# A change to a kernel

A Trainium2 kernel in raw Bass. Each change is traced through the code before it is run; then its result is given, and at the end why.

## The inputs

From the reference program:

~~~python
D_MODEL = 1024
BATCH = 1
SEQ = 256
DEPTH = 1
DEC_BATCH = 8
DEC_SEQ = 1
PAST_LEN = 2048
PAGE_SIZE = 128
POOL_WIDTH = D_MODEL // 2
POOL_GROUPS = 4
POOL_GROUP_DIM = POOL_WIDTH // POOL_GROUPS
POOL_WINDOWS = (2, 4, 8, 16)
POOL_HIST = max(POOL_WINDOWS) - 1
MLSTM_WIDTH = D_MODEL - POOL_WIDTH
MLSTM_HEADS = 4
HEAD_DIM = MLSTM_WIDTH // MLSTM_HEADS
CHUNK = 128
MIX_WIDTH = POOL_WIDTH + MLSTM_WIDTH
IN_COLS = POOL_WIDTH + 4 * MLSTM_WIDTH + 2 * MLSTM_HEADS
N_EXPERTS = 32
TOP_K = 4
D_FF = D_MODEL
SWIGLU_ALPHA = 1.702
SWIGLU_LIMIT = 7.0
MOE_BLOCK = 128
PLE_DIM = 256
DN_ALPHA = (2 * DEPTH) ** 0.25
DN_BETA = (8 * DEPTH) ** -0.25
LN_EPS = 1e-5
F32 = jnp.float32
kernel_name = 'hybrid_pool_mlstm_moe_deepnorm_step'
_drawn_inputs = setup_inputs
def setup_inputs(seed: int = 0) -> dict:
    key = jax.random.key(seed)
    ks = jax.random.split(key, 27)
    def nrm(k, shape, s):
        return s * jax.random.normal(k, shape, F32)
    H, dh = MLSTM_HEADS, HEAD_DIM
    return {
        'x_prompt': nrm(ks[0], (BATCH, SEQ, D_MODEL), 1.0),
        'x_sample': nrm(ks[1], (DEC_BATCH, DEC_SEQ, D_MODEL), 1.0),
        'state_pool': nrm(ks[2], (DEPTH, DEC_BATCH, POOL_HIST, POOL_WIDTH), 1.0),
        'state_mlstm_C': nrm(ks[3], (DEPTH, DEC_BATCH, H, dh, dh), 0.1),
        'state_mlstm_n': nrm(ks[4], (DEPTH, DEC_BATCH, H, dh), 0.1),
        'state_mlstm_m': nrm(ks[5], (DEPTH, DEC_BATCH, H), 0.5),
        'p_prompt': nrm(ks[6], (DEPTH, BATCH, SEQ, PLE_DIM), 1.0),
        'p_sample': nrm(ks[7], (DEPTH, DEC_BATCH, DEC_SEQ, PLE_DIM), 1.0),
        'w_in': nrm(ks[8], (DEPTH, D_MODEL, IN_COLS), D_MODEL ** -0.5),
        'b_i': nrm(ks[9], (DEPTH, H), 0.1),
        'b_f': jax.random.uniform(ks[10], (DEPTH, H), F32, 3.0, 6.0),
        'w_pool': nrm(ks[11], (DEPTH, POOL_GROUPS, POOL_GROUP_DIM, POOL_GROUP_DIM), POOL_GROUP_DIM ** -0.5),
        'pool_scale': 1.0 + nrm(ks[12], (DEPTH, POOL_WIDTH), 0.1),
        'mh_g': 1.0 + nrm(ks[13], (DEPTH, MLSTM_WIDTH), 0.1),
        'w_out': nrm(ks[14], (DEPTH, MIX_WIDTH, D_MODEL), DN_BETA * MIX_WIDTH ** -0.5),
        'ln1_g': 1.0 + nrm(ks[15], (DEPTH, D_MODEL), 0.1),
        'ln1_b': nrm(ks[16], (DEPTH, D_MODEL), 0.02),
        'w_router': nrm(ks[17], (DEPTH, D_MODEL, N_EXPERTS), D_MODEL ** -0.5),
        'b_router': nrm(ks[18], (DEPTH, N_EXPERTS), 0.01),
        'w_mlp1': nrm(ks[19], (DEPTH, N_EXPERTS, D_MODEL, 2 * D_FF), D_MODEL ** -0.5),
        'b_mlp1': nrm(ks[20], (DEPTH, N_EXPERTS, 2 * D_FF), 0.02),
        'w_mlp2': nrm(ks[21], (DEPTH, N_EXPERTS, D_FF, D_MODEL), DN_BETA * D_FF ** -0.5),
        'b_mlp2': nrm(ks[22], (DEPTH, N_EXPERTS, D_MODEL), 0.02),
        'ln2_g': 1.0 + nrm(ks[23], (DEPTH, D_MODEL), 0.1),
        'ln2_b': nrm(ks[24], (DEPTH, D_MODEL), 0.02),
        'w_ple': nrm(ks[25], (DEPTH, PLE_DIM, D_MODEL), DN_BETA * PLE_DIM ** -0.5),
        'w_ple_gate': nrm(ks[26], (DEPTH, D_MODEL, D_MODEL), D_MODEL ** -0.5),
    }
def setup_inputs(seed=0):
    import zlib
    import numpy as np
    out = dict(_drawn_inputs(seed))
    spreads = {}
    factors = {'b_router': 3.347, 'b_mlp1': 8.0, 'b_mlp2': 6.29, 'ln2_b': 2.974}
    for name, (base, spread) in spreads.items():
        noise = np.random.default_rng([zlib.crc32(name.encode()), seed]).standard_normal(out[name].shape)
        drawn = base * np.exp(spread * noise) if base else spread * noise
        out[name] = __import__('jax').numpy.asarray(drawn.astype(out[name].dtype))
    for name, factor in factors.items():
        out[name] = (out[name] * factor).astype(out[name].dtype)
    return out
~~~

## The kernel

This version passes the check below. Parts that the changes do not touch are left out, as marked.

~~~python
from contextlib import ExitStack
import numpy as np
import concourse.bass as bass
from concourse import mybir
F32 = mybir.dt.float32
BF16 = mybir.dt.bfloat16
I32 = mybir.dt.int32
U32 = mybir.dt.uint32
ALU = mybir.AluOpType
ACT = mybir.ActivationFunctionType
AX = mybir.AxisListType
P = 128
D = 1024
KD = D // P
SEQ = 256
SAMPLES = 8
# ... lines 17 to 24 left out
EXPERTS = 32
# ... lines 26 to 28 left out
BLOCK = 64
PASSES = -(-TOK // BLOCK)
STEP = 4
TABLE = PASSES * EXPERTS + 2 * STEP
# ... lines 33 to 38 left out
SLOTS = 16
SLOT = 2048
UNITS = 12
# ... lines 42 to 47 left out
C_ID, C_CAUSAL, C_BEFORE, C_ONES, C_SLOT = 0, 128, 256, 384, 512
# ... lines 49 to 81 left out
def build(nc, consts, x_prompt, x_sample, state_pool, state_C, state_n, state_m, p_prompt, p_sample,
# ... lines 83 to 86 left out
    with ExitStack() as ctx:
# ... lines 88 to 90 left out
        def sem(name):
            if name not in sems:
                sems[name] = ctx.enter_context(nc.semaphore(name))
            return sems[name]
        ctx.enter_context(nc.allow_non_contiguous_dma(reason="gate columns and small states"))
        ring = sb("ring", [P, SLOTS, SLOT])
        cst = sb("cst", [P, C_END])
        xreg = sb("xreg", [P, 3 * D + 8])
        lnreg = sb("lnreg", [P, 2 * D + 8])
        late = [sb("late", [P, SLOT])[:, :], lnreg[:, 0:SLOT]]
# ... lines 101 to 110 left out
        hist_mix = sb("hist_mix", [P, D])
# ... lines 112 to 119 left out
        bank = [ctx.enter_context(nc.psum_tensor(f"bank{b}", [P, 512], F32)) for b in range(8)]
# ... lines 121 to 129 left out
        ident = cst[:, C_ID:C_ID + P]
        ones = cst[:, C_ONES:C_ONES + P]
        eps = cst[:, C_EPS:C_EPS + 1]
        xtok = xreg[:, 0:3 * D].rearrange("p (c d) -> p c d", c=3)
# ... lines 134 to 199 left out
        moe = proj[:, :, :].rearrange("p t n -> p (t n)")
        off = [0]
        def part(n):
            off[0] += n
            return moe[:, off[0] - n:off[0]]
        late.append(part(SLOT))
        pos_table = part(3 * TABLE).rearrange("p (c n) -> p c n", c=3)
# ... lines 207 to 211 left out
        routing_at = off[0]
        logits = part(3 * EXPERTS).rearrange("p (c e) -> p c e", c=3)
        row_term = part(3 * EXPERTS).rearrange("p (c e) -> p c e", c=3)
        weight = part(3 * EXPERTS).rearrange("p (c e) -> p c e", c=3)
        top = part(3 * 8).rearrange("p (c k) -> p c k", c=3)
        peak = part(3)
        idx4 = part(4)
        gsum = part(4)
        gate_sum = part(6).rearrange("p (c k) -> p c k", c=3)
        oh4 = part(TOPK * EXPERTS).rearrange("p (k e) -> p k e", k=TOPK)
# ... lines 222 to 228 stand in the diff
        lin = part(256)
# ... lines 230 to 246 stand in the diff
        sample_sum = hist_mix[:, 512:768]
        onehot16 = sb("onehot16", [3 * 32, BLOCK], BF16)[:, :]
# ... lines 249 to 255 left out
        total = xT[:, :, :].rearrange("p k n -> p (k n)")[:, 0:2 * D].rearrange("p (c d) -> p c d", c=2)
# ... lines 257 to 270 left out
        def unit_weights(e, u):
            if u < 8:
                rows_ = w_mlp1[0, e, (u - u % 2) * P:(u - u % 2 + 2) * P, :].rearrange("(p a) f -> p a f", a=2)
# ... lines 274 to 277 left out
        def pair_place(slot):
            return ring[:, slot:slot + 2, :].rearrange("p s f -> p (s f)")
        def gate_out(c):
            return ring[:, 10 + c, 0:D]
        def final(c, n):
            return total[0:n, c, :] if c < 2 else xtok[0:n, 2, :]
        LAST_BANKS = {0: (bank[7], bank[4]), 1: (bank[2], bank[3]), 2: (bank[5], bank[0])}
# ... lines 285 to 291 stand in the diff
        def slot_of(body_unit):
            return (FIRST + body_unit) % SLOTS
# ... lines 294 to 296 left out
        before = [2 if s < 4 else 1 if s < 10 else 0 for s in range(SLOTS)]
        @block.sync
        def _(sp):
            for c in (0, 1, 2):
                t0, n = CHUNKS[c]
                src = x_prompt[0, t0:t0 + n, :] if c < 2 else x_sample[:, 0, :]
                sp.dma_start(xtok[0:n, c, :], src).then_inc(sem(f"x_in{c}"), 16)
# ... lines 304 to 317 left out
            sp.wait_ge(sem("pool_chain"), 1)
# ... lines 319 to 328 left out
            for g in range(3):
                rows_ = slice(g * EXPERTS, (g + 1) * EXPERTS)
                sp.dma_start(bsrc[rows_, 0:2 * FF], b_mlp1[0]).then_inc(sem("bias_in"), 16)
                sp.dma_start(bsrc[rows_, 2 * FF:3 * FF], b_mlp2[0]).then_inc(sem("bias_in"), 16)
# ... lines 333 to 367 left out
            def load_late(u):
                sp.dma_start(late[u], unit_weights(EXPERTS - 2 * STEP, u)).then_inc(sem("late_in"), 16)
# ... lines 370 to 375 left out
            for c in range(2):
                sp.dma_start(xtok[:, c, :], x_prompt[0, c * P:(c + 1) * P, :]).then_inc(sem("x_again"), 16)
            sp.wait_ge(sem("rest_cleared"), 1)
            sp.dma_start(xtok[0:SAMPLES, 2, :], x_sample[:, 0, :]).then_inc(sem("x_again"), 16)
            sp.wait_ge(sem("tile_ps"), 20)
            load_next(4)
# ... lines 382 to 407 stand in the diff
            def load_body(e, done, closing=0):
# ... lines 409 to 414 stand in the diff
                        sp.wait_ge(sem("units_used"), done + (n - SLOTS + 2))
                        sp.dma_start(ring[:, slot_of(n + 1), :], unit_weights(e, u + 1)).then_inc(sem(f"slot{slot_of(n)}"), 16)
                        continue
                    sp.wait_ge(sem("units_used"), done + (n - SLOTS + 2))
                    if single:
                        for a in range(2):
                            s = slot_of(n + a)
                            sp.dma_start(ring[:, s, :], unit_weights(e + j, u + a)).then_inc(sem(f"slot{s}"), 16)
# ... lines 423 to 429 left out
            npass = sp.value_load(extra[0:1, 0:1], min_val=0, max_val=PASSES - 1) + 1
            with sp.If(npass > 1):
                with sp.Fori(1, npass) as b:
                    load_body(last - STEP, b * (EXPERTS * UNITS) - 2 * STEP * UNITS)
                    load_body(last, b * (EXPERTS * UNITS) - STEP * UNITS)
                    with sp.Fori(0, bodies - 2) as i:
                        load_body(i * STEP, b * (EXPERTS * UNITS) + i * (STEP * UNITS))
            sp.nop()
            used = npass * (EXPERTS * UNITS)
            load_body(last - STEP, used - 2 * STEP * UNITS, 1)
            load_body(last, used - STEP * UNITS, 2)
            def wait_slot(s):
# ... lines 442 to 449 stand in the diff
                    wait_slot(9)
                sp.dma_start(ring[:, 6 + i, :].rearrange("p (k n) -> p k n", k=2),
# ... lines 452 to 469 left out
        def _(pe):
            pe.wait_ge(sem("pool_chain"), 2)
# ... lines 472 to 565 left out
            def sample_rows(i):
# ... lines 567 to 571 left out
                pe.transpose(bank[6][0:STATES, i * HD:(i + 1) * HD], scol[:, i, :], ident).then_inc(sem("srow_ps"), 1)
# ... lines 573 to 627 left out
            pe.matmul(bank[7][:, EXPERTS:2 * EXPERTS], ones[0:1, :], brout[:, :], start=False, stop=True)\
              .then_inc(sem("wsum_ps"), 1)
# ... lines 630 to 661 left out
            def router(c, done):
                t0, n = CHUNKS[c]
                pe.wait_ge(sem("x1T_done"), done)
# ... lines 665 to 684 left out
            pe.transpose(bank[7][0:STATES, 0:P], scq, ident).then_inc(sem("scq_ps"), 1)
# ... lines 686 to 691 left out
            for h in range(HEADS):
                pe.transpose(bank[4][:, h * P:(h + 1) * P], CT[:, h, 0:HD], ident)
            pe.transpose(bank[3][0:HEADS, 0:P], CT[:, :, HD], ident).then_inc(sem("cfin_ps"), 1)
            pe.wait_ge(sem("sample_heads"), 2)
# ... lines 696 to 707 stand in the diff
                w = ring[:, k // 2, :].rearrange("p (k n) -> p k n", k=2)
                for q in range(4):
# ... lines 710 to 716 stand in the diff
            pe.wait_ge(sem("wsum_ready"), 2)
# ... lines 718 to 724 left out
            mix(1, second, range(6, KD), (1,))
# ... lines 726 to 743 stand in the diff
                    pe.matmul(bank[3][:, EXPERTS:2 * EXPERTS], before16[0:m, :], mask[0:m, 1, :], start=False, stop=False)
# ... lines 745 to 749 left out
            def gather_chunk(c):
                m = CHUNKS[c][1]
                for h in range(2):
                    last = pe.matmul(bank[2][BLOCK * h:BLOCK * (h + 1), :], onehot[0:m, c, 0:BLOCK],
                                     xtok[0:m, c, 512 * h:512 * h + 512], start=(c == 0), stop=(c == 1))
                return last
# ... lines 756 to 762 left out
            pe.matmul(bank[3][:, 0:3 * EXPERTS], ones16[0:1, :], far_row, start=True, stop=False)
# ... lines 764 to 778 stand in the diff
                        if c < 2:
                            where, rows_ = onehot[0:m, c, 0:BLOCK], xtok[0:m, c, 512 * h:512 * h + 512]
                        else:
                            where, rows_ = onehot16, sample_parts[:, 512 * h:512 * h + 512]
                        last = pe.matmul(bank[2][BLOCK * h:BLOCK * (h + 1), :], where, rows_, start=(c == 0), stop=(c == 2))
                last.then_inc(sem("gathered"), 1)
# ... lines 785 to 810 left out
            def landed(u, i4, closing):
                s = slot_of(u)
                if closing == 2 and u // UNITS == STEP - 1 and (u % UNITS) // 2 * 2 in SINGLES:
                    seen = landings(u) if u % 2 == 0 else 1
                    pe.wait_ge(sem(f"slot{s}"), i4 * 12 + 16 * (before[s] + seen) if u % 2 == 0 else 16 * (before[s] + 1))
# ... lines 816 to 821 stand in the diff
                pe.wait_ge(sem("h_read"), n * 2 + 1)
# ... lines 823 to 833 left out
                for k in range(KD):
                    u = UNITS * j + k
                    s = slot_of(u)
                    rows_ = ring[:, s, :]
                    pe.wait_ge(sem("xgT_done"), n * KD + k + 1)
                    if closing == 1 and j == 0 and k < len(late):
                        pe.wait_ge(sem("late_in"), 16 * len(late))
                        rows_ = late[k]
# ... lines 842 to 847 left out
                    if k < KD - 2:
                        product(k, rows_, 0)
                        product(k, rows_, 1).then_inc(sem("units_used"), 1)
                    elif k == KD - 2:
                        product(k, ring[:, s, :], 0)
                    else:
                        product(k, ring[:, s, :], 0).then_inc(sem("first_half"), 1)
                        for back in (1, 0):
                            product(k - back, ring[:, s - back, :], 1).then_inc(sem("units_used"), 1)
# ... lines 857 to 863 left out
                    elif k == 5:
                        combine(2, (j + 1) % 2)
                if not final_one:
                    if j == 0:
                        pe.wait_ge(sem("sample_moved"), 7)
# ... lines 869 to 874 stand in the diff
                        pe.matmul(bank[2][:, 0:384], ident, xtok[:, 0, 0:384], start=True, stop=True)
                for m in range(4):
                    if m == 0:
                        pe.wait_ge(sem("act_ready"), n * 2 + 2)
                    last = pe.transpose(bank[3][:, m * P:(m + 1) * P], act_out[:, m * P:(m + 1) * P], ident)
# ... lines 880 to 888 left out
                for k in range(8):
                    u = UNITS * j + 8 + k // 2
                    s = slot_of(u)
                    if k % 2 == 0:
                        landed(u, i4, closing)
                    w = ring[:, s, :].rearrange("p (a f) -> p a f", a=2)
                    t, m = k // 4, k % 4
                    for h in range(2):
                        last = pe.matmul(bank[4][BLOCK * h:BLOCK * (h + 1), :], aT[:, m, BLOCK * t:BLOCK * (t + 1)],
# ... lines 898 to 916 stand in the diff
                for j in range(STEP):
                    expert(n + j, j)
            for closing in (1, 2):
                for j in range(STEP):
                    expert(npass * EXPERTS + (closing - 3) * STEP + j, j, closing)
            pe.wait_ge(sem("p_in"), 48)
            pe.wait_ge(sem("h_read"), npass * (2 * EXPERTS) + 1)
            pe.wait_ge(sem("xgT_done"), npass * (EXPERTS * KD))
            for k in range(2):
                last = pe.transpose(P_BANK[:, k * P:(k + 1) * P], ring[:, 5, k * P:(k + 1) * P], ident)
            last.then_inc(sem("pT_ps"), 1)
            pe.wait_ge(sem("out_done"), npass * EXPERTS + 1)
            done = npass * (3 * EXPERTS)
            pe.wait_ge(sem("comb_read"), done + 1)
            pe.wait_ge(sem("hotT_done"), npass * EXPERTS)
            combine(0, (STEP - 1) % 2, LAST_BANKS[0])
            combine(2, (STEP - 1) % 2, LAST_BANKS[2])
# ... lines 934 to 946 stand in the diff
                n = CHUNKS[c][1]
# ... lines 948 to 956 left out
            def gate_piece(c, i, before):
                t0, n = CHUNKS[c]
                for k in range(KD):
# ... lines 960 to 962 left out
                        pe.wait_ge(sem(f"pgate_in{k // 2}"), 16)
# ... lines 964 to 970 stand in the diff
            pe.wait_ge(sem("comb_read"), done + 3)
# ... lines 972 to 975 left out
            pe.wait_ge(sem("comb_read"), done + 4)
            pe.wait_ge(sem("ple_done"), 5)
# ... lines 978 to 988 left out
        def _(dve):
# ... lines 990 to 1012 left out
            def more(ins, name="dve_chain"):
                counts[name] = counts.get(name, 0) + 1
                ins.then_inc(sem(name), 1)
# ... lines 1016 to 1054 left out
            f_, i_ = s_gate[:, 1:2], s_gate[:, 0:1]
# ... lines 1056 to 1172 left out
            dve.memset(xtok[:, 2, 0:D // 2], 0.0).then_inc(sem("rest_cleared"), 1)
# ... lines 1174 to 1211 left out
            ins.then_inc(sem("shT_done"), 1)
# ... lines 1213 to 1255 left out
            def peak_of(i):
                c = ORDER[i]
                n = CHUNKS[c][1]
                more(TS(peak[0:n, c:c + 1], top[0:n, c, 0:1], -1.0, None, ALU.mult), "top_ready")
# ... lines 1260 to 1323 left out
            def hot_turned(n, parity):
                dve.wait_ge(sem("hotT_ps"), n + 1)
                TS(hotT[:, parity, :], bank[5][:, 0:TOK], cst[:, bass.ds(n + C_PLACE, 1)], None, ALU.is_equal)\
                  .then_inc(sem("hotT_done"), 1)
# ... lines 1328 to 1346 left out
            def expert(n, j, final_one=False):
                for c in range(2):
                    dve.wait_ge(sem("comb_ps"), n * 3 + 1 + c)
                    accumulate(c, n, (bank[7], bank[4]))
# ... lines 1351 to 1363 stand in the diff
                    else:
                        dve.wait_ge(sem("units_used"), n * UNITS + 8)
                    hb = bank[q][:, :].rearrange("p (f two) -> p two f", two=2)
                    dve.wait_ge(sem("act_ready"), n * 2 + q)
                    TS(glu, hb[:, 0, :], LIMIT, None, ALU.min).then_inc(sem("halves_ready"), 1)
                    TS(lin, hb[:, 1, :], LIMIT, -LIMIT, ALU.min, ALU.max).then_inc(sem("halves_ready"), 1)
                    dve.wait_ge(sem("halves_ready"), n * 4 + 2 * q + 2)
                    STT(lin, lin, 1.0, glu, ALU.add, ALU.mult).then_inc(sem("h_read"), 1)
                    dve.wait_ge(sem("h_read"), n * 2 + q + 2)
                    dve.wait_ge(sem("sig_ready"), n * 2 + q + 1)
                    TT(act_out.rearrange("p (a q x) -> p q x a", a=4, q=2)[:, q], lin.rearrange("p (x a) -> p x a", a=4),
                       sig.rearrange("p (x a) -> p x a", a=4), ALU.mult).then_inc(sem("act_ready"), 1)
                if not final_one:
                    hot_turned(n + 1, (j + 1) % 2)
                    turned(n + 1)
                dve.wait_ge(sem("comb_read"), n * 3 + 4)
# ... lines 1380 to 1387 left out
            step(dve.tensor_copy(extra[:, :], gsum[:, 1:2]), "passes_ready")
            one_hot(None, 0)
# ... lines 1390 to 1417 stand in the diff
            dve.wait_ge(sem("passes_ready"), 1)
            npass = dve.value_load(extra[0:1, 0:1], min_val=0, max_val=PASSES - 1) + 1
            dve.wait_ge(sem("gates_table"), 1)
            with dve.Fori(0, npass * EXPERTS - STEP, STEP) as n:
                for j in range(STEP):
                    expert(n + j, j)
            for j in range(STEP):
                expert(npass * EXPERTS - STEP + j, j, j == STEP - 1)
            done = npass * (3 * EXPERTS)
# ... lines 1427 to 1450 left out
            def output(c, s, sig, embedded, rows=None):
# ... lines 1452 to 1454 left out
                dve.wait_ge(sem("ple_done"), embedded)
                step(TT(gate, gate, (ring[0:n, c, :] if rows is None else rows)[:, s], ALU.mult))
                step(TT(final(c, n)[:, s], final(c, n)[:, s], gate, ALU.add), "y_done")
            dve.wait_ge(sem("comb_ps"), done + 1)
# ... lines 1459 to 1461 left out
            dve.wait_ge(sem("comb_ps"), done + 2)
            accumulate(2, npass * EXPERTS, LAST_BANKS[2])
            dve.wait_ge(sem("comb_ps"), done + 3)
# ... lines 1465 to 1467 left out
            dve.wait_ge(sem("sample_moved"), 11)
# ... lines 1469 to 1481 left out
        def _(act):
            act.dma_start(ident, consts[:, C_ID:C_ID + P]).then_inc(sem("x_in0"), 16)
# ... lines 1484 to 1500 left out
            act.copy(gate_parts, bank[6][:, 0:TOK]).then_inc(sem("gates_done"), 1)
# ... lines 1502 to 1519 left out
            def bias_part(part_):
                r = slice(0, (3 - part_) * EXPERTS)
                act.copy(bias_parts[r, :], bsrc[r, :]).then_inc(sem("bias_cast"), 1)
# ... lines 1523 to 1543 left out
            act.copy(ktok[:, 1], bank[5][:, :].rearrange("p (h d) -> p h d", h=HEADS)).then_inc(sem("ktok_done"), 1)
# ... lines 1545 to 1559 left out
            act.copy(vtok[:, 1, :, 0:HD], bank[3][:, :].rearrange("p (h d) -> p h d", h=HEADS)).then_inc(sem("vtok_done"), 1)
# ... lines 1561 to 1565 left out
            act.wait_ge(sem("wsum_ps"), 1)
            act.copy(row_terms, bank[7][:, 0:2 * EXPERTS]).then_inc(sem("terms_done"), 1)
            empty_tile(19)
            act.wait_ge(sem("cfin_ps"), 1)
            act.copy(urow[:, :], bank[7][0:HIST + SAMPLES, :]).then_inc(sem("cfin_done"), 1)
# ... lines 1571 to 1576 left out
            act.copy(ncol_out[:, :], bank[3][0:HEADS, 0:P]).then_inc(sem("cfin_done"), 1)
            act.copy(Cfin, bank[4][:, :].rearrange("p (h d) -> p h d", h=HEADS)).then_inc(sem("cfin_done"), 1)
# ... lines 1579 to 1582 left out
            def ln1_rows(i, c, turned):
# ... lines 1584 to 1586 left out
                for half in range(2):
                    x = xtok[0:n, c, 512 * half:512 * half + 512]
                    act.activation(x, x, ACT.Identity, bias=ln1_shift[c][0:n, :], scale=row_rstd[c][0:n, :])\
                       .then_inc(sem("ln1_ready"), 1)
            def turned_rows(c, half, count):
                t0, n = CHUNKS[c]
                b, at = TURNED[c][half]
                ks, width = (4, P) if c < 2 else (KD, n)
# ... lines 1595 to 1603 left out
            def parts_out(i):
                c = ORDER[i]
                act.wait_ge(sem("part_ps"), i + 1)
                act.copy(LOGIT_PARTS[c], logits_bank[c][:, 0:CHUNKS[c][1]]).then_inc(sem("part_done"), 1)
            def top_exp(i):
                c = ORDER[i]
                n = CHUNKS[c][1]
# ... lines 1611 to 1619 stand in the diff
                act.copy(mix2[:, 256 * q:256 * q + 256], bank[3][32 * q:32 * q + SAMPLES, 0:256])\
# ... lines 1621 to 1629 left out
            for half in range(2):
                act.dma_start(eout[BLOCK * half:BLOCK * half + 1, :], ln1_b[0:1, 512 * half:512 * half + 512])\
                   .then_inc(sem("ln1_in"), 16)
# ... lines 1633 to 1635 left out
            turned_quarter(1)
# ... lines 1637 to 1648 stand in the diff
                if not final_one:
                    act.wait_ge(sem("gathered"), n + 2)
                    act.copy(hist_mix[:, 0:512], bank[2][:, :]).then_inc(sem("xg_copied"), 1)
                act.wait_ge(sem("aT_ps"), n + 1)
# ... lines 1653 to 1692 stand in the diff
            act.activation(warm, eps, ACT.Sqrt)
# ... lines 1694 to 1697 left out
            def turned_x2(i, c, ks):
                t0, n = CHUNKS[c]
                for k in ks:
# ... lines 1701 to 1704 left out
                       .then_inc(sem("x2T_done"), 1)
# ... lines 1706 to 1712 stand in the diff
            last_root(0, 0)
# ... lines 1714 to 1718 left out
            act.wait_ge(sem("comb_read"), npass * (3 * EXPERTS) + 3)
            for q in range(4):
                act.copy(sample_row.rearrange("b (h q j) -> b q h j", h=2, q=4)[:, q],
                         sample_sum[32 * q:32 * q + SAMPLES, :].rearrange("b (h j) -> b h j", h=2))\
                   .then_inc(sem("sample_moved"), 1)
# ... lines 1724 to 1728 left out
            for q in range(4):
                act.copy(ring[0:SAMPLES, 2, 256 * q:256 * q + 256], embedded_samples[32 * q:32 * q + SAMPLES, :])\
                   .then_inc(sem("ple_done"), 1)
# ... lines 1732 to 1738 left out
        def _(pool):
# ... lines 1740 to 1742 left out
                ins.then_inc(sem("pool_chain"), 1)
                pool.wait_ge(sem("pool_chain"), chain[0])
# ... lines 1745 to 1775 left out
                        .then_inc(sem("pool_chain"), 1)
                pool.wait_ge(sem("pool_chain"), chain[0])
# ... lines 1778 to 1808 left out
            step(pool.memset(combine_in, 0.0))
# ... lines 1810 to 1815 stand in the diff
                pool.wait_ge(sem("gate4_ready"), i + 1)
# ... lines 1817 to 1829 stand in the diff
INPUTS = ["x_prompt", "x_sample", "state_pool", "state_mlstm_C", "state_mlstm_n", "state_mlstm_m", "p_prompt",
          "p_sample", "w_in", "b_i", "b_f", "w_pool", "pool_scale", "mh_g", "w_out", "ln1_g", "ln1_b", "w_router",
          "b_router", "w_mlp1", "b_mlp1", "w_mlp2", "b_mlp2", "ln2_g", "ln2_b", "w_ple", "w_ple_gate"]
OUTPUTS = [(1, SEQ, D), (SAMPLES, 1, D), (1, 1, HIST, 4 * P), (1, 1, HEADS, HD, HD), (1, 1, HEADS, HD), (1, 1, HEADS),
# ... lines 1834 to 1847 left out
~~~

## The check

Each version is built for the chip and then run in the instruction-level simulator with its race detector on. The run must end, and the outputs must be finite and agree with the reference within bounds. A version can fail by a data race, a semaphore race, a deadlock, NaN or inf, wrong values, a read of memory that it has not written, or a refusal by the build. The simulator fills memory that was never written with NaN and refuses most reads of bytes that still belong to an earlier tile. The race detector takes semaphore waits and drains, with what follows from them, as order. Queue order serves between TensorE's matmuls and transposes, except in the row-tile case below; on another engine it does not order a compute instruction's write after an earlier compute instruction's read, whatever the distance. It also counts as data races, when nothing orders them, two engines on one PSUM bank and 32-partition quadrant, reads included; two matmuls from different row tiles of one tiling mode into one bank and quadrant; and two Pool instructions in which different Q7 cores both read or both write the same 16 partitions, the cores being counted from each operand's start partition. A wait on an engine's compute instruction covers its earlier compute instructions. Most reads of SBUF or PSUM bytes last written under another tensor's name are refused, padding included.

## Change 1, to the kernel above

~~~diff
--- before.py
+++ after.py
@@ -222,7 +222,6 @@
         logit_parts = part(P + SAMPLES + P)
         LOGIT_PARTS = {0: logit_parts[:, 0:P], 2: logit_parts[:, P:P + SAMPLES], 1: logit_parts[:, P + SAMPLES:]}
         places = part(3 * 2 * EXPERTS).rearrange("p (c r e) -> p c r e", c=3, r=2)
-        early_pT = part(2 * (P + SAMPLES)).rearrange("p (k n) -> p k n", k=2)
         assert off[0] <= TILES * TOK
         off[0] = routing_at
         glu = part(256)
@@ -230,17 +229,18 @@
         sig = part(256)
         act_out = part(512)
         assert off[0] <= TILES * TOK
-        part_high = moe[0:SAMPLES, routing_at:routing_at + D // 2].bitcast(BF16)
-        part_mid = moe[0:SAMPLES, routing_at + D // 2:routing_at + D].bitcast(BF16)
         sample_row = ring[0:SAMPLES, 3, 0:D]
-        early_wple = lnreg[:, 0:2 * D].rearrange("p (k n) -> p k n", k=2)
-        early_p = hist_mix[:, 512:1024].rearrange("p (i k) -> p i k", i=2)
+        wple_sb = late[0].rearrange("p (k n) -> p k n", k=2)
+        later_p = xtok[:, 2, 512:1024].rearrange("p (i k) -> p i k", i=2)
+        later_pT = lnreg[:, 0:2 * (P + SAMPLES)].rearrange("p (k n) -> p k n", k=2)
         mix_flat = mixT[:, :, :].rearrange("p k n -> p (k n)")
         eout = mix_flat[:, 0:512]
         hotT = mix_flat[:, 512:512 + 2 * TOK].rearrange("p (b t) -> p b t", b=2)
         combine_in = mix_flat[:, 0:512 + 2 * TOK]
         embedded_rows = mix_flat[:, 1088:1088 + D]
         embedded_samples = hist_mix[:, 768:1024]
+        part_high = embedded_rows[0:SAMPLES, 0:D // 2].bitcast(BF16)
+        part_mid = embedded_rows[0:SAMPLES, D // 2:D].bitcast(BF16)
         aT = wpool[:, :, :]
         sample_parts = xtok[0:3 * 32, 2, :].bitcast(BF16)[:, 0:D]
         xg_of_pairs = hist_mix[:, 0:512].rearrange("p (b x a) -> p b a x", b=2, a=2)
@@ -285,7 +285,9 @@
         QUARTERS = (bank[7], bank[6])
         EARLY_PLACES = bank[4][:, 256:256 + 2 * EXPERTS]
         P_BANK = bank[1][:, 0:2 * P]
-        EMBED_BANKS = {0: (bank[1], bank[6]), 1: (bank[4], bank[7]), 2: (bank[5],)}
+        EMBED_BANKS = (bank[1], bank[6])
+        LATER = bank[5]
+        LATER_AT = {(1, 1): 0, (1, 2): 1, (1, 3): 2, (2, 0): 3}
         GATE_BANKS = {0: (bank[5][:, :], bank[0][:, :]), 2: (bank[1][:, 0:256],),
                       1: (bank[5][:, :], bank[0][:, 0:256], bank[2][:, 0:256])}
         PIECES = {0: (slice(0, 512), slice(512, 1024)), 1: (slice(0, 512), slice(512, 768), slice(768, 1024))}
@@ -382,26 +384,20 @@
             sp.wait_ge(sem("pool_ps"), 4)
             sp.wait_ge(sem("z_ready"), 4)
             sp.dma_start(ln1_row, ln1_g.partition_broadcast(P).rearrange("p o d -> p (o d)"))\
-              .then_inc(sem("ln1_in"), 16)
+              .then_inc(sem("gamma_in"), 16)
             load_late(0)
             load_late(2)
-            sp.wait_ge(sem("wsum_ps"), 1)
-            sp.dma_start(early_p[:, 0, :], p_prompt[0, 0, P:2 * P, :]).then_inc(sem("p_in"), 16)
-            sp.dma_start(early_p[0:SAMPLES, 1, :], p_sample[0, :, 0, :]).then_inc(sem("p_in"), 16)
             sp.wait_ge(sem("Cnew_done"), 1)
             load_next(10)
             sp.dma_start(C_sample[0].rearrange("b h v k -> v (b h) k"), Cst).then_inc(sem("C_out"), 16)
-            sp.wait_ge(sem("shT_done"), 1)
             sp.wait_ge(sem("cfin_ps"), 2)
-            sp.dma_start(early_wple, w_ple[0].rearrange("(k p) n -> p k n", p=P)).then_inc(sem("ple_in"), 16)
+            load_late(1)
             sp.wait_ge(sem("mix_ps"), 3)
             load_next(12)
             sp.wait_ge(sem("C_out"), 16)
             load_next(6)
             sp.wait_ge(sem("mix_ps"), 5)
             load_next(14)
-            sp.wait_ge(sem("ple_ps"), 3)
-            load_late(1)
             for n in range(SLOTS, UNITS * STEP, 2):
                 sp.wait_ge(sem("units_used"), n - SLOTS + 2)
                 load_next(n)
@@ -409,6 +405,12 @@
                 for n in range(0, UNITS * STEP, 2):
                     j, u = divmod(n, UNITS)
                     single = closing == 2 and j == STEP - 1 and u in SINGLES
+                    if closing == 1 and n == UNITS + 6:
+                        sp.wait_ge(sem("units_used"), done + len(late))
+                        sp.wait_ge(sem("part_rest"), 2)
+                        sp.dma_start(later_p[:, 0, :], p_prompt[0, 0, P:2 * P, :]).then_inc(sem("p_in"), 16)
+                        sp.dma_start(later_p[0:SAMPLES, 1, :], p_sample[0, :, 0, :]).then_inc(sem("p_in"), 16)
+                        sp.dma_start(wple_sb, w_ple[0].rearrange("(k p) n -> p k n", p=P)).then_inc(sem("ple_in"), 16)
                     if closing == 1 and j == 0 and u + 1 < len(late):
                         continue
                     if closing == 1 and j == 0 and u < len(late):
@@ -442,8 +444,6 @@
                 sp.wait_ge(sem("units_used"), used + ((s - FIRST) % SLOTS + 1 - SLOTS))
             wait_slot(5)
             sp.dma_start(ring[:, 5, 0:PLE], p_prompt[0, 0, 0:P, :]).then_inc(sem("p_in"), 16)
-            sp.dma_start(ring[:, 4, :].rearrange("p (k n) -> p k n", k=2),
-                         w_ple[0].rearrange("(k p) n -> p k n", p=P)).then_inc(sem("ple_in"), 16)
             wait_slot(7)
             for i in range(4):
                 if 6 + i == 8:
@@ -696,12 +696,6 @@
             pe.transpose(bank[7][:, P:P + STATES], srow[:, SY, :], ident[0:STATES, 0:STATES])\
               .then_inc(sem("scq_ps"), 1)
             pe.wait_ge(sem("hT_done"), 2)
-            pe.wait_ge(sem("p_in"), 32)
-            for i, n in ((0, P), (1, SAMPLES)):
-                for k in range(2):
-                    last = pe.transpose(bank[6][:, 256 * k + P * i:256 * k + P * i + n],
-                                        early_p[0:n, i, k * P:(k + 1) * P], ident[0:n, 0:n])
-            last.then_inc(sem("pT_ps"), 1)
             pe.wait_ge(sem("shT_done"), 1)
             pe.wait_ge(sem("cfin_done"), 3)
             for k in range(KD):
@@ -710,7 +704,6 @@
                     last = pe.matmul(bank[3][32 * q:32 * q + SAMPLES, 0:256], mixT[:, k, SEQ:TOK],
                                      w[:, k % 2, 256 * q:256 * q + 256], start=(k == 0), stop=(k == KD - 1))
             last.then_inc(sem("mix_ps"), 1)
-            pe.wait_ge(sem("pT_done"), 1)
             turn_rows(0, 0, 1)
             turn_rows(0, 1, 2)
             mix(1, second, range(4, KD), (0,))
@@ -726,18 +719,6 @@
             turn_quarter(0)
             turn_quarter(1)
             router(1, 6)
-            def early_embedding(half, ks):
-                for k in ks:
-                    last = pe.matmul(EMBED_BANKS[1][half][:, :], early_pT[:, k, 0:P],
-                                     early_wple[:, k, 512 * half:512 * half + 512], start=(k == 0), stop=(k == 1))
-                if ks[-1] == 1:
-                    last.then_inc(sem("ple_ps"), 1)
-            def early_samples():
-                for k in range(2):
-                    for q in range(4):
-                        last = pe.matmul(EMBED_BANKS[2][0][32 * q:32 * q + SAMPLES, 0:256], early_pT[:, k, P:P + SAMPLES],
-                                         early_wple[:, k, 256 * q:256 * q + 256], start=(k == 0), stop=(k == 1))
-                last.then_inc(sem("ple_ps"), 1)
             def count_places(a, later):
                 m = CHUNKS[a][1]
                 if a == 1:
@@ -764,15 +745,12 @@
             count_places(0, (1,))
             count_places(2, (1,))
             logit_rows(2)
-            pe.wait_ge(sem("ple_in"), 16)
-            early_samples()
             pe.wait_ge(sem("ln1_ready"), 4)
             pe.wait_ge(sem("onehot_ready"), 1)
             gather_chunk(0)
-            gather_chunk(2)
             pe.wait_ge(sem("mask_ready"), 3)
             count_places(1, ()).then_inc(sem("pos_ps"), 1)
-            early_embedding(0, (0,))
+            gather_chunk(2)
             def gather(n):
                 for c, (_, m) in enumerate(CHUNKS):
                     for h in range(2):
@@ -816,6 +794,29 @@
                 elif u % 2 == 0:
                     missing = 1 if closing and s == slot_of(0) else 0
                     pe.wait_ge(sem(f"slot{s}"), i4 * 12 + 16 * (before[s] + landings(u) - missing))
+            def later_embedding(i, n):
+                pe.wait_ge(sem("hotT_done"), n + 2)
+                if i == 0:
+                    pe.wait_ge(sem("p_in"), 32)
+                    for i_, m in ((0, P), (1, SAMPLES)):
+                        for k in range(2):
+                            last = pe.transpose(LATER[:, 256 * k + P * i_:256 * k + P * i_ + m],
+                                                later_p[0:m, i_, k * P:(k + 1) * P], ident[0:m, 0:m])
+                    last.then_inc(sem("pT_ps"), 1)
+                elif i < 3:
+                    half = i - 1
+                    pe.wait_ge(sem("pT_done"), 1)
+                    pe.wait_ge(sem("ple_in"), 16)
+                    for k in range(2):
+                        last = pe.matmul(LATER[:, :], later_pT[:, k, 0:P], wple_sb[:, k, 512 * half:512 * half + 512],
+                                         start=(k == 0), stop=(k == 1))
+                    last.then_inc(sem("ple_ps"), 1)
+                else:
+                    for k in range(2):
+                        for q in range(4):
+                            last = pe.matmul(LATER[32 * q:32 * q + SAMPLES, 0:256], later_pT[:, k, P:P + SAMPLES],
+                                             wple_sb[:, k, 256 * q:256 * q + 256], start=(k == 0), stop=(k == 1))
+                    last.then_inc(sem("ple_ps"), 1)
             def expert(n, j, closing=0):
                 i4 = n - j
                 final_one = closing == 2 and j == STEP - 1
@@ -869,6 +870,11 @@
                     pe.wait_ge(sem("onehot_ready"), n * 3 + 6)
                     gather(n + 1)
                     pe.wait_ge(sem("hotT_done"), n + 1)
+                    emptied = LATER_AT.get((closing, j - 1) if j else (closing - 1, STEP - 1))
+                    if emptied == 0:
+                        pe.wait_ge(sem("pT_done"), 1)
+                    elif emptied is not None:
+                        pe.wait_ge(sem("ple_done"), emptied)
                     spread_places((j + 1) % 2)
                 if final_one:
                     for _ in range(2):
@@ -898,19 +904,18 @@
                                          w[:, k % 2, 512 * h:512 * h + 512], start=False, stop=(k == 7))
                     if k % 2 == 1:
                         last.then_inc(sem("units_used"), 1)
+                if (closing, j) in LATER_AT:
+                    later_embedding(LATER_AT[closing, j], n)
             pe.wait_ge(sem("ln1_ready"), 6)
             pe.wait_ge(sem("onehot_ready"), 2)
             gather_chunk(1).then_inc(sem("gathered"), 1)
             turn_places()
             pe.wait_ge(sem("xg_copied"), 1)
             turn_gathered()
-            early_embedding(0, (1,))
-            early_embedding(1, (0, 1))
             pe.wait_ge(sem("places_split"), 1)
-            pe.wait_ge(sem("ple_done"), 1)
             pe.wait_ge(sem("onehot_ready"), 3)
             spread_places(0)
-            pe.wait_ge(sem("ln1_in"), 48)
+            pe.wait_ge(sem("ln1_in"), 32)
             pe.wait_ge(sem("passes_ready"), 1)
             npass = pe.value_load(extra[0:1, 0:1], min_val=0, max_val=PASSES - 1) + 1
             with pe.Fori(0, npass * EXPERTS - 2 * STEP, STEP) as n:
@@ -934,13 +939,12 @@
             pe.wait_ge(sem("xg_copied"), npass * EXPERTS)
             combine(1, (STEP - 1) % 2, LAST_BANKS[1])
             pT = ring[:, 5, 768:768 + 2 * P].rearrange("p (k n) -> p k n", k=2)
-            wple_sb = ring[:, 4, :].rearrange("p (k n) -> p k n", k=2)
             def gate_weights(k):
                 return ring[:, 6 + k // 2, :].rearrange("p (k n) -> p k n", k=2)[:, k % 2, :]
             def embedding():
                 for half in range(2):
                     for k in range(2):
-                        last = pe.matmul(EMBED_BANKS[0][half][:, :], pT[:, k, :],
+                        last = pe.matmul(EMBED_BANKS[half][:, :], pT[:, k, :],
                                          wple_sb[:, k, half * 512:half * 512 + 512], start=(k == 0), stop=(k == 1))
                     last.then_inc(sem("ple_ps"), 1)
             def turn_x2(c, before):
@@ -964,7 +968,6 @@
                     last = pe.matmul(GATE_BANKS[c][i], x2T[:, k, t0:t0 + n], gate_weights(k)[:, PIECES[c][i]],
                                      start=(k == 0), stop=(k == KD - 1))
                 last.then_inc(sem("gate_ps"), 1)
-            pe.wait_ge(sem("ple_in"), 32)
             pe.wait_ge(sem("pT_done"), 2)
             embedding()
             turn_x2(0, 0)
@@ -1351,13 +1354,11 @@
                 dve.wait_ge(sem("gathered"), n + 1)
                 dve.wait_ge(sem("out_done"), n + 1)
                 if j == 0:
-                    dve.wait_ge(sem("sample_moved"), 5)
+                    dve.wait_ge(sem("sample_moved"), 7)
                 if not final_one:
                     one_hot(n + 1, (j + 1) % 2)
                 dve.wait_ge(sem("comb_ps"), n * 3 + 3)
                 accumulate(2, n, (bank[7], bank[4]))
-                if j == 0:
-                    dve.wait_ge(sem("sample_moved"), 7)
                 for q in range(2):
                     if q == 0:
                         dve.wait_ge(sem("first_half"), n + 1)
@@ -1390,28 +1391,27 @@
             def begin_sum(dst, c, name):
                 n = CHUNKS[c][1]
                 step(STT(dst, xtok[0:n, c, :], ALPHA, ln1_row[0:n, :], ALU.mult, ALU.mult), name)
+            more(dve.memset(sample_sum, 0.0))
             dve.wait_ge(sem("pos_ps"), 3)
             step(dve.tensor_copy(place_parts, bank[3][0:2 * EXPERTS, 0:TOK]))
             lower = slice(EXPERTS, 2 * EXPERTS)
             step(TT(place_parts[lower, :], bank[3][lower, 0:TOK], place_parts[lower, :], ALU.subtract), "places_split")
             dve.wait_ge(sem("small_out"), 16 * SMALL_OUTS)
             turned(0)
-            for i in range(3):
-                peak_of(i)
-            more(dve.memset(sample_sum, 0.0))
             for c in range(3):
                 more(TT(pos_table[:, c, EXPERTS:PASSES * EXPERTS].rearrange("p (b e) -> p b e", b=PASSES - 1),
                         first[:, c, :].unsqueeze(1).to_broadcast([P, PASSES - 1, EXPERTS]),
                         cst[:, C_BLK + 1:C_BLK + PASSES].unsqueeze(2).to_broadcast([P, PASSES - 1, EXPERTS]), ALU.add))
-            hot_turned(0, 0)
-            dve.wait_ge(sem("ln1_in"), 16)
-            begin_sum(total[:, 0, :], 0, "total_ready")
-            dve.wait_ge(sem("ple_ps"), 3)
+            dve.wait_ge(sem("gamma_in"), 16)
             dve.wait_ge(sem("dve_chain"), counts["dve_chain"])
             for q in range(4):
                 groups = [a.rearrange("b (h q j) -> b q h j", h=2, q=4)[:, q] for a in (xtok[0:SAMPLES, 2, :], ln1_row[0:SAMPLES, :])]
                 more(STT(sample_sum[32 * q:32 * q + SAMPLES, :].rearrange("b (h j) -> b h j", h=2), groups[0], ALPHA,
                          groups[1], ALU.mult, ALU.mult), "sample_begun")
+            for i in range(3):
+                peak_of(i)
+            hot_turned(0, 0)
+            begin_sum(total[:, 0, :], 0, "total_ready")
             for i in range(3):
                 gates_of(i)
             begin_sum(total[:, 1, :], 1, "total_ready")
@@ -1611,9 +1611,6 @@
                 act.wait_ge(sem("top_ready"), i + 1)
                 act.activation(weight[0:n, c, :], logits[0:n, c, :], ACT.Exp, bias=peak[0:n, c:c + 1])\
                    .then_inc(sem("top_exp"), 1)
-            act.wait_ge(sem("pT_ps"), 1)
-            act.wait_ge(sem("shT_done"), 1)
-            act.copy(early_pT, bank[6][:, :].rearrange("p (k n) -> p k n", k=2)[:, :, 0:P + SAMPLES]).then_inc(sem("pT_done"), 1)
             ln1_root(0, 0)
             act.wait_ge(sem("mix_ps"), 3)
             for q in range(4):
@@ -1637,12 +1634,21 @@
             ln1_root(2, 1)
             parts_out(2)
             ln1_rows(2, 1, 6)
-            act.wait_ge(sem("ple_ps"), 1)
-            act.copy(embedded_samples, EMBED_BANKS[2][0][:, 0:256]).then_inc(sem("ple_done"), 1)
-            def embedded_early(half):
-                act.wait_ge(sem("ple_ps"), half + 2)
-                act.copy(embedded_rows[:, 512 * half:512 * half + 512], EMBED_BANKS[1][half][:, :]).then_inc(sem("ple_done"), 1)
-            def expert(n, j, final_one=False):
+            act.wait_ge(sem("ln1_ready"), 4)
+            act.copy(part_high, xtok[0:SAMPLES, 2, :]).then_inc(sem("part_cast"), 1)
+            def later_embedded(i):
+                if i == 0:
+                    act.wait_ge(sem("pT_ps"), 1)
+                    act.copy(later_pT, LATER[:, :].rearrange("p (k n) -> p k n", k=2)[:, :, 0:P + SAMPLES])\
+                       .then_inc(sem("pT_done"), 1)
+                elif i < 3:
+                    act.wait_ge(sem("ple_ps"), i)
+                    act.copy(embedded_rows[:, 512 * (i - 1):512 * i], LATER[:, :]).then_inc(sem("ple_done"), 1)
+                else:
+                    act.wait_ge(sem("ple_ps"), 3)
+                    act.copy(embedded_samples, LATER[:, 0:256]).then_inc(sem("ple_done"), 1)
+            def expert(n, j, closing=0):
+                final_one = closing == 2 and j == STEP - 1
                 for q in range(2):
                     act.wait_ge(sem("halves_ready"), n * 4 + 2 * q + 1)
                     act.activation(sig, glu, ACT.Sigmoid, scale=SIG).then_inc(sem("sig_ready"), 1)
@@ -1653,40 +1659,38 @@
                 act.copy(aT, bank[3][:, :].rearrange("p (m s) -> p m s", m=4)).then_inc(sem("aT_done"), 1)
                 act.wait_ge(sem("units_used"), n * UNITS + UNITS)
                 act.copy(eout, bank[4][:, :]).then_inc(sem("out_done"), 1)
+                if (closing, j) in LATER_AT:
+                    later_embedded(LATER_AT[closing, j])
             act.wait_ge(sem("gathered"), 1)
             act.copy(hist_mix[:, 0:512], bank[2][:, :]).then_inc(sem("xg_copied"), 1)
             warm = stat[:, 57:58]
-            embedded_early(0)
+            act.wait_ge(sem("sample_begun"), 4)
+            for q in range(1, 3):
+                act.copy(pos_table[32 * q:32 * q + SAMPLES, 2, :], pos_table[0:SAMPLES, 2, :])\
+                   .then_inc(sem("sample_moved"), 1)
             for i in range(3):
                 top_exp(i)
+            act.wait_ge(sem("part_rest"), 1)
+            act.copy(part_mid, xtok[0:SAMPLES, 2, :]).then_inc(sem("part_cast"), 1)
+            act.wait_ge(sem("part_cast"), 2)
+            act.copy(sample_parts[32:32 + SAMPLES, :], part_mid).then_inc(sem("sample_moved"), 1)
             act.activation(warm, eps, ACT.Sigmoid)
-            embedded_early(1)
-            act.wait_ge(sem("ple_done"), 3)
             act.nop().then_inc(sem("out_done"), 1)
+            act.wait_ge(sem("part_rest"), 2)
+            act.copy(sample_parts[0:SAMPLES, :], part_high).then_inc(sem("sample_moved"), 1)
             act.wait_ge(sem("gates_table"), 2)
             for q in range(1, 4):
                 act.copy(gate_table[32 * q:32 * q + SAMPLES, 2, :], gate_table[0:SAMPLES, 2, :])\
                    .then_inc(sem("sample_moved"), 1)
-            act.wait_ge(sem("sample_begun"), 4)
-            act.wait_ge(sem("ple_ps"), 3)
-            act.copy(part_high, xtok[0:SAMPLES, 2, :]).then_inc(sem("part_cast"), 1)
-            for q in range(1, 3):
-                act.copy(pos_table[32 * q:32 * q + SAMPLES, 2, :], pos_table[0:SAMPLES, 2, :])\
-                   .then_inc(sem("sample_moved"), 1)
-            act.wait_ge(sem("part_rest"), 1)
-            act.copy(part_mid, xtok[0:SAMPLES, 2, :]).then_inc(sem("part_cast"), 1)
-            act.wait_ge(sem("part_cast"), 2)
-            act.copy(sample_parts[32:32 + SAMPLES, :], part_mid).then_inc(sem("sample_moved"), 1)
-            act.wait_ge(sem("part_rest"), 2)
-            act.copy(sample_parts[0:SAMPLES, :], part_high).then_inc(sem("sample_moved"), 1)
             act.wait_ge(sem("sample_moved"), 7)
             act.wait_ge(sem("passes_ready"), 1)
             npass = act.value_load(extra[0:1, 0:1], min_val=0, max_val=PASSES - 1) + 1
-            with act.Fori(0, npass * EXPERTS - STEP, STEP) as n:
+            with act.Fori(0, npass * EXPERTS - 2 * STEP, STEP) as n:
                 for j in range(STEP):
                     expert(n + j, j)
-            for j in range(STEP):
-                expert(npass * EXPERTS - STEP + j, j, j == STEP - 1)
+            for closing in (1, 2):
+                for j in range(STEP):
+                    expert(npass * EXPERTS + (closing - 3) * STEP + j, j, closing)
             pT = ring[:, 5, 768:768 + 2 * P].rearrange("p (k n) -> p k n", k=2)
             act.wait_ge(sem("pT_ps"), 2)
             act.copy(pT, P_BANK.rearrange("p (k t) -> p k t", k=2)).then_inc(sem("pT_done"), 1)
@@ -1706,7 +1710,7 @@
             def embedded():
                 for half in range(2):
                     act.wait_ge(sem("ple_ps"), 4 + half)
-                    act.copy(ring[:, 0, 512 * half:512 * half + 512], EMBED_BANKS[0][half][:, :]).then_inc(sem("ple_done"), 1)
+                    act.copy(ring[:, 0, 512 * half:512 * half + 512], EMBED_BANKS[half][:, :]).then_inc(sem("ple_done"), 1)
             def opened(c, i, count):
                 act.wait_ge(sem("gate_ps"), count)
                 act.activation(gate_out(c)[:, PIECES[c][i]], GATE_BANKS[c][i], ACT.Sigmoid).then_inc(sem("sig_done"), 1)
@@ -1810,6 +1814,13 @@
             for half in range(2):
                 step(pool.memset(hotT[BLOCK * half:BLOCK * half + 1, 1, :], 1.0))
             pool.engine_nop().then_inc(sem("sum_cleared"), 1)
+            rows_ = xtok[0:SAMPLES, 2, :]
+            pool.wait_ge(sem("sample_begun"), 4)
+            pool.wait_ge(sem("gathered"), 1)
+            pool.wait_ge(sem("part_cast"), 1)
+            pool.tensor_tensor(rows_, rows_, part_high, ALU.subtract).then_inc(sem("part_rest"), 1)
+            pool.wait_ge(sem("part_cast"), 2)
+            pool.tensor_tensor(sample_parts[64:64 + SAMPLES, :], rows_, part_mid, ALU.subtract).then_inc(sem("part_rest"), 1)
             for i, c in enumerate(ORDER):
                 n = CHUNKS[c][1]
                 table = gate_table[0:n, c, 1:1 + PASSES * EXPERTS].rearrange("p (b e) -> p b e", b=PASSES)
@@ -1817,13 +1828,6 @@
                 step(pool.tensor_scalar(table, weight[0:n, c, :].unsqueeze(1).to_broadcast([n, PASSES, EXPERTS]),
                                         gate_sum[0:n, c, 1:2], None, ALU.mult))
             pool.engine_nop().then_inc(sem("gates_table"), 1)
-            rows_ = xtok[0:SAMPLES, 2, :]
-            pool.wait_ge(sem("sample_begun"), 4)
-            pool.wait_ge(sem("gathered"), 1)
-            pool.wait_ge(sem("part_cast"), 1)
-            pool.tensor_tensor(rows_, rows_, part_high, ALU.subtract).then_inc(sem("part_rest"), 1)
-            pool.wait_ge(sem("part_cast"), 2)
-            pool.tensor_tensor(sample_parts[64:64 + SAMPLES, :], rows_, part_mid, ALU.subtract).then_inc(sem("part_rest"), 1)
             pool.wait_ge(sem("total_ready"), 2)
             for i, src in enumerate((ln2_g, ln2_b)):
                 pool.dma_start(ln2_cols[:, i, :], src[0].rearrange("(k p) -> p k", p=P)).then_inc(sem("ln2_cols_in"), 16)
~~~

### Trace

1. Hunks in order.
- `early_pT` is dropped; `part_high`/`part_mid` move into `embedded_rows`; new are `wple_sb` (`late[0]`), `later_p` (`xtok[:, 2, 512:1024]`) and `later_pT` (`lnreg`).
- `EMBED_BANKS` becomes banks 1 and 6; `LATER = bank[5]`; `LATER_AT`.
- SP: `ln1_row` signals `gamma_in`; early p and `w_ple` loads go; `load_late(1)` follows `cfin_ps` 2; three new loads in the closing-1 body; the second `w_ple` load goes.
- PE: early transposes and embeddings go, with the waits `p_in` 32, `pT_done` 1, `ple_in` 16/32, `ple_done` 1; `gather_chunk(2)` moves; `later_embedding`; `ln1_in` 48 becomes 32.
- DVE: `sample_moved` 7 comes earlier; the prologue is reordered.
- ACT: the `early_pT` copy goes; the `part_high` copy comes earlier; `later_embedded`; the loop ends `2 * STEP` early; the wait `ple_done` 3 before the `out_done` nop goes.
- Pool: the split block moves ahead of the gate table.

2. Counts. `p_in`: 32 from the new loads, 48 with ring slot 5, as PE's final wait expects. `pT_ps`/`pT_done`: 1 at (1,1), 2 at the end. `ple_ps`/`ple_done`: 1, 2, 3 at (1,2), (1,3), (2,0), then 4 and 5. `ple_in`: one load, waited at (1,2) on PE, which covers the final `embedding()`. `ln1_in`: two ACT DMAs give 32. `sample_moved`: 2+1+1+3 = 7. All agree.

3. Can a later load fill `p_in` 32? Slot 5's load follows `wait_slot(5)`, which needs `units_used` at least `used - 14`. With npass = 1, used = 384, and PE's wait sits after expert 25 at count 312. The value 370 comes only after that wait has passed.

4. Bank 5 at closing 1, npass = 1, experts 24 to 28. Expert 25 (j=1): `spread_places` is taken as the bank 5 writer, since `hot_turned` reads `bank[5]` after `hotT_ps`; its body is left out. DVE's `hot_turned(26)` brings `hotT_done` to 27, and `later_embedding` waits `n + 2` = 27. ACT copies after `pT_ps` 1. Expert 26: `emptied = LATER_AT[(1,1)] = 0`, wait `pT_done` 1 before `spread_places`. Expert 27: key (1,2) gives `ple_done` 1. Expert 28 (closing 2, j=0): key (1,3) gives `ple_done` 2. Expert 29: key (2,0) gives `ple_done` 3. For closing 1, j=0 the key (0,3) is absent; in the loop, (0,·) and (-1,3) are absent. DVE's next read waits `hotT_ps`, which follows each of these waits. The four sample groups write separate quadrants, each with `start=(k == 0)`; the Trainium skill, PSUM — Partial Sum Buffer, states that groups in different quadrants of a bank are independent.

5. `wple_sb` over `late[0]`: PE reads `late[0..2]` in units 0 to 2 of expert 24. For k < 6 the second product increments `units_used`. SP waits `done + len(late)` = 288 + 3 = 291, the count after unit 2. The tensor is the same, and 2 × 1024 fills `SLOT` = 2048. Does SP block PE? The previous load, n = 16, already waited 288 + 2, so one more unit suffices.

6. `later_pT` is `lnreg[:, 0:272]`, inside `late[1]`. ACT writes it after `pT_ps` 1, a PE increment later than unit 1 of expert 24, so the read is covered. The earlier `load_late(1)` overwrites `lnreg` after `cfin_ps` 2; the old `early_wple` load wrote the same 2048 columns there but also waited `shT_done` 1, which is gone. `Cnew_done` 1 and `cfin_ps` 2 remain. The other views of `lnreg` are left out, so what `shT_done` guarded cannot be named; it also fits `early_p`'s neighbour block only loosely, and the point stays open.

7. `later_p` against `sample_parts`: `bitcast(BF16)[:, 0:D]` covers fp32 columns 0 to 511, and `later_p` covers 512 to 1023, so they are disjoint. Earlier users of the upper half, rows 0 to 7, include ACT's two casts, DVE's `sample_begun`, Pool's two subtractions and `gather_chunk(2)`. SP waits `part_rest` 2, and Pool itself waited `part_cast` 2, `sample_begun` 4 and `gathered` 1. In the loop, `gather` uses `sample_parts` for c = 2. `final(2)` writes the half again after `sample_moved` 11, behind ACT's `pT_ps` waits. The transposes read `[0:128, 0]` and `[0:8, 1]`, both loaded; ACT copies columns 0:136 of each 256, all written.

8. `part_high`/`part_mid` in `mix_flat[0:8, 1088:2112]`. The first write follows `ln1_ready` 4, after `parts_out(2)` and `ln1_rows(2, 1, 6)` on ACT. PE's last `mixT` read, `mix(1, second, range(6, KD), (1,))`, precedes `router(1, 6)`, and `parts_out(2)` waits `part_ps` 3 on a later PE instruction. With TOK = 264, `combine_in` ends at 1040, below 1088. The overwrite by `embedded_rows` at expert 26 follows ACT's own wait `sample_moved` 7 and `part_rest` 2, covering ACT's and Pool's reads. Is `ln1_ready` 4 the sample chunk? `peak`-order 0, 2, 1 appears in `ln1_rows(2, 1, 6)`, two increments each, so 4 completes chunk 2.

9. Pool's subtraction writes `xtok[0:8, 2, :]` after `gathered` 1, which rides on `gather_chunk(1)`, behind the moved `gather_chunk(2)`. Bank 2 still opens with c = 0 and stops with c = 1.

10. ACT's `pos_table` copies now wait only `sample_begun` 4, as before. The quadrant-0 DVE writes precede the `dve_chain` wait ahead of those STTs. The destination rows 32 and 64 are also written by DVE's full-partition TT, completed by the same wait.

11. Deadlock in the new prologue. ACT waits `sample_begun` 4; DVE reaches it after `turned(0)`, which needs PE's `turn_gathered` after `xg_copied` 1, given by ACT just before. `top_exp` needs `peak_of`, right after. ACT's `part_rest` 1 needs Pool, whose three waits are met without ACT's later work. Pool's gate table needs `gates_of`, which needs `top_exp` and `hot_turned(0, 0)`; PE's `spread_places(0)` needs `places_split` and `onehot_ready` 3, from earlier DVE code. `small_out` producers are left out.

12. Bank 4, 7 and 6 after the removed waits. The nop's `out_done` 1 formerly followed ACT's reads of banks 4, 7 and 5, which no longer happen there. The nop by itself would not order the earlier `xg_copied` copy, but ACT's wait `part_cast` 2 ahead of it does, and PE waits `xg_copied` separately. `pT_done` 1 ahead of `turn_rows` guarded ACT's bank 6 copy; the removed transposes had entered bank 6 after `hT_done` 2, which stays. The removed ACT wait on `shT_done` guarded the `early_pT` write only, as printed; PE still waits `shT_done` 1.

13. DVE: `memset(sample_sum)` moves earlier, onto `hist_mix[:, 512:768]`, whose `early_p` reader is gone; it is counted in `dve_chain` before the STTs. `sample_moved` 7 before `one_hot(n + 1)` needs `gates_table` 2 from DVE and Pool, both before the loop. `begin_sum` of `total[:, 0]` runs later than before and after `gamma_in`.

14. Weighing. No printed line shows an unordered pair, a miscount or a cycle. The riskiest new access is the bank 5 write in `later_embedding`, closed by `pe.wait_ge(sem("hotT_done"), n + 2)` and the `emptied` waits. The open point is `load_late(1)` without `shT_done`, which the printed lines do not decide. The forecast is a pass.

Verdict before the run: it passes the check (chance of passing: 62 in 100).

### Result

The version failed with a data race.

~~~text
RaceCondition: Serialization hazard (Pool instruction with Q7 core 0 writing SBUF partitions 64-79 then Pool instruction with Q7 core 4 writing SBUF partitions 64-79): the earlier instruction is Pool instruction #112 and engine Pool is only synchronized with Pool instructions through #111 when the current instruction issues; two Q7 cores both reading, or both writing, the same 16 SBUF partitions at the same time can corrupt data and hang the Pool engine (seen on trn2 hardware). Make the Pool engine wait for the earlier instruction's completion before it issues the current one.
Earlier instruction:
I-5802 :  PL TensorTensor wait:S[part_cast]>=2 out=[dt.bfloat16@xreg_set+398336:[[6160, 8], [1, 1024]]] in=[dt.float32@xreg_set+2048:[[3080, 8], [1, 1024]], dt.bfloat16@mixT_set+3200:[[4224, 8], [1, 1024]]] op=AluOpType.subtract  update:S[part_rest]++1
Current instruction:
I-5804 :  PL TensorScalarPtr wait:S[gate4_ready]>=1 out=[dt.float32@proj_set+2553:[[5280, 128], [1, 160]]] in=[dt.float32@proj_set+3955:[[5280, 128], [0, 5], [1, 32]], dt.float32@proj_set+4087:[[5280, 128], [1, 1]]] op0=AluOpType.mult reverse0=False op1=AluOpType.bypass reverse1=False apply_transpose=False is_tensor_scalar_addr=False is_scalar_tensor_tensor=False is_tensor_tensor_scan=False negate_second_output=False  update:S[pool_chain]++1
~~~

## Trying a fix

The message names two Pool instructions. The earlier, I-5802, is the second subtraction: it writes `sample_parts[64:64 + SAMPLES, :]`, and cores are counted from start partition 64, so core 0 writes 64-79. The current, I-5804, is the first gate-table `tensor_scalar`, starting at partition 0 over 128 rows; 64 / 16 gives core 4 for the same range. Pool's synchronization reaches only #111, the first subtraction, covered by the wait `part_cast` 2; the earlier one is #112. The change moved the split block ahead of the table loop, whose `gate4_ready` wait does not cover #112. A repair can make Pool wait for its own `part_rest` 2 before the table. Waiting directly after the second subtraction covers every table instruction and keeps the new order. The first subtraction uses core 0 on partitions 0-15 and needs nothing more.

~~~diff
--- before.py
+++ after.py
@@ -1822,4 +1822,5 @@
             pool.wait_ge(sem("part_cast"), 2)
             pool.tensor_tensor(sample_parts[64:64 + SAMPLES, :], rows_, part_mid, ALU.subtract).then_inc(sem("part_rest"), 1)
+            pool.wait_ge(sem("part_rest"), 2)
             for i, c in enumerate(ORDER):
                 n = CHUNKS[c][1]
~~~

The wait holds the gate table until #112 has finished, so cores 0 and 4 cannot both write partitions 64-79 at once. It adds no increment, and both counts of `part_rest` come from instructions already issued by Pool, so no cycle or miscount arises. No space changes. What remains is a fault later in the run that this one hid: the shared bank 5, or the reused `late[0]` and `lnreg`. Their printed waits appear sufficient, so a pass is more likely than not. Chance of passing: 80 in 100.

The patched version passed the check.

The pass confirms that `pool.wait_ge(sem("part_rest"), 2)` cures the race: it is a real completion wait, in the simulator and not run on a chip. It adds no more order than needed, since the first table write spans all 128 rows. It gives up only the overlap between the second subtraction and the start of the gate table; the moved split block stays in front. The printed lines show no second place to mend.

## Why change 1 failed

The deciding rule, from the check's description, counts as a race two unordered Pool instructions in which different Q7 cores both read or both write the same 16 partitions, whatever the bytes; here both write. The Trainium skill, GPSIMD Engine Reference, states that consecutive Pool instructions are no barrier between cores. In the passing kernel the split block came behind the `step`-waited table writes, and the next printed Pool work was a semaphore wait and DMAs, so no 128-partition Pool compute write followed it.

The trace in hindsight. No step paired the moved block with the Pool instruction that now follows it; step 11 looked at the gate table only for a deadlock. Step 1 noted the move, step 9 checked only the first subtraction against `gather_chunk`, and step 7 treated `sample_parts` only by byte columns. Step 14 then claimed "No printed line shows an unordered pair", although the diff prints the two neighbours with only a `gate4_ready` wait between them.

Step 6's open point, `load_late(1)` without `shT_done`, stands unchanged in the patched version, so the simulator does not object to it. Step 8's reading of `ln1_rows(2, 1, 6)` holds: `c` is 1 at `i` = 2, so chunk 1 comes last and count 4 completes chunk 2. Step 10's "as before" is inexact: the old `pos_table` copies also followed a wait on `ple_ps` 3.

To carry over. When Pool instructions are reordered, check each one against the later Pool instructions that no wait orders behind it, by core and partition as well as by bytes. The cores are counted from each operand's start partition. If different cores both read or both write the same 16 partitions, Pool must have the earlier instruction's completion behind it, by a wait on it, a wait that implies it or an explicit drain, before it issues the later one.
